# A change to a kernel

A Trainium2 kernel in raw Bass. Each change is traced through the code before it is run; then its result is given, and at the end why.

## The inputs

From the reference program:

~~~python
D_MODEL = 2048
BATCH = 1
SEQ = 512
DEPTH = 1
MEM_LEN = 256
EPS = 1e-6
HG_HEADS = 6
HG_DK = 128
HG_DV = 128
HG_WIDTH = HG_HEADS * HG_DK
HG_CHUNK = 64
DIL_GROUPS = ((128, 1), (512, 4), (2048, 16))
DIL_HEADS_PER_GROUP = 4
DIL_HEADS = DIL_HEADS_PER_GROUP * len(DIL_GROUPS)
DIL_HEAD_DIM = 64
DIL_WIDTH = DIL_HEADS * DIL_HEAD_DIM
DIL_QBLOCK = 128
ALIBI_MAX = 8.0
MEM_HEADS = 4
MEM_HEAD_DIM = 128
MEM_WIDTH = MEM_HEADS * MEM_HEAD_DIM
N_BRANCH = 3
MIX_WIDTH = HG_WIDTH + DIL_WIDTH + MEM_WIDTH
N_IN = 5 * HG_WIDTH + 3 * DIL_WIDTH + MEM_WIDTH + N_BRANCH * D_MODEL
PEER_HEADS = 8
PEER_NKEYS = 128
PEER_N_EXPERTS = PEER_NKEYS * PEER_NKEYS
PEER_HALF = 128
PEER_QDIM = 2 * PEER_HALF
PEER_TOPK = 16
PEER_TBLOCK = 64
kernel_name = "hybrid_hgrn2_dilated_mem_peer_encoder"
_drawn_inputs = setup_inputs
def setup_inputs(seed: int = 0) -> dict:
    key = jax.random.key(seed)
    ks = jax.random.split(key, 20)
    f32 = jnp.float32
    def nrm(k, shape, scale):
        return jax.random.normal(k, shape, f32) * scale
    D = D_MODEL
    return {
        "x": nrm(ks[0], (BATCH, SEQ, D), 1.0),
        "mem": nrm(ks[1], (BATCH, MEM_LEN, D), 1.0),
        "g_mix": 1.0 + nrm(ks[2], (DEPTH, D), 0.02),
        "w_in": nrm(ks[3], (DEPTH, D, N_IN), D ** -0.5),
        "b_gate": nrm(ks[4], (DEPTH, N_BRANCH * D), 0.02),
        "lb_fwd_logits": nrm(ks[5], (DEPTH + 1, HG_WIDTH), 0.1),
        "lb_bwd_logits": nrm(ks[6], (DEPTH + 1, HG_WIDTH), 0.1),
        "g_hgrn": 1.0 + nrm(ks[7], (DEPTH, HG_DV), 0.02),
        "w_mem_kv": nrm(ks[8], (DEPTH, D, 2 * MEM_WIDTH), D ** -0.5),
        "g_mem": 1.0 + nrm(ks[9], (DEPTH, D), 0.02),
        "w_up": nrm(ks[10], (DEPTH, MIX_WIDTH, D), MIX_WIDTH ** -0.5),
        "w_out": nrm(ks[11], (DEPTH, D, D), D ** -0.5),
        "g_ffn": 1.0 + nrm(ks[12], (DEPTH, D), 0.02),
        "w_peer_q": nrm(ks[13], (DEPTH, D, PEER_HEADS * PEER_QDIM), D ** -0.5),
        "peer_sub_keys": nrm(ks[14], (DEPTH, 2, PEER_NKEYS, PEER_HALF), PEER_HALF ** -0.5),
        "peer_u": nrm(ks[15], (DEPTH, PEER_N_EXPERTS, D), D ** -0.5),
        "peer_v": nrm(ks[16], (DEPTH, PEER_N_EXPERTS, D), 0.5),
        "g_final": 1.0 + nrm(ks[17], (D,), 0.02),
    }
def setup_inputs(seed=0):
    import zlib
    import numpy as np
    out = dict(_drawn_inputs(seed))
    spreads = {}
    factors = {'b_gate': 5.08, 'g_hgrn': 14.327, 'g_mem': 7.655, 'g_final': 7.988, 'g_ffn': 3.147}
    for name, (base, spread) in spreads.items():
        noise = np.random.default_rng([zlib.crc32(name.encode()), seed]).standard_normal(out[name].shape)
        drawn = base * np.exp(spread * noise) if base else spread * noise
        out[name] = __import__('jax').numpy.asarray(drawn.astype(out[name].dtype))
    for name, factor in factors.items():
        out[name] = (out[name] * factor).astype(out[name].dtype)
    return out
~~~

## The kernel

This version passes the check below. Parts that the changes do not touch are left out, as marked.

~~~python
from contextlib import ExitStack
import concourse.bass as bass
from concourse import mybir
ALU = mybir.AluOpType
ACT = mybir.ActivationFunctionType
F32 = mybir.dt.float32
F32R = mybir.dt.float32r
U32 = mybir.dt.uint32
I32 = mybir.dt.int32
AX_X = mybir.AxisListType.X
P = 128
D = 2048
KT = D // P
T = 512
TT = T // P
MEM = 256
MT = MEM // P
EPS = 1e-6
# ... lines 19 to 44 left out
C_UP = C_H + HG * N_H
C_OUT = C_UP + KT
C_PQ = C_OUT + KT
# ... lines 48 to 62 left out
C_ID, C_ONE, C_DM = 0, P, 2 * P
# ... lines 64 to 74 left out
class Steps:
    def __init__(self, sem, names, base=0):
        self.sem, self.names, self.n = sem, list(names), len(names)
        self.where = {s: k + 1 for k, s in enumerate(self.names)}
        self.base, self.next = base, 0
        assert len(self.where) == self.n
    def done(self, instruction, name):
        assert self.names[self.next % self.n] == name, (self.names[self.next % self.n], name)
        self.next += 1
        instruction.then_inc(self.sem, 1)
    def at(self, name, it=0):
        return it * self.n + (self.base + self.where[name])
    def wait(self, eng, name, it=0):
        eng.wait_ge(self.sem, self.at(name, it))
    def wait_iterations(self, eng, it):
        eng.wait_ge(self.sem, it * self.n + self.base)
# ... lines 91 to 97 stand in the diff
        return act, dve
    return act, dve + xn + (lo if r == 1 else [])
def mem_names():
    u = [(h, tt) for h in range(MH) for tt in range(TT)]
    pe = [f"vt{h}" for h in range(MH)] + [f"sc{h}{tt}" for h, tt in u[:2]]
    for k, (h, tt) in enumerate(u):
# ... lines 104 to 107 left out
    def steps(names, k):
        return [f"{s}{u[k][0]}{u[k][1]}" for s in names] if k < len(u) else []
    dve += steps(("mx", "nm"), 0) + steps(("mx", "nm"), 1) + steps(("rc", "sp"), 0)
    for k, (h, tt) in enumerate(u):
        dve += steps(("rc", "sp"), k + 1) + [f"ev{h}{tt}"] + ([f"ov{h - 1}"] if h and tt == 0 else [])
        dve += steps(("mx", "nm"), k + 2)
# ... lines 114 to 170 left out
def encoder_block_kernel(nc, x_t, mem_t, const, level_mask, params, sub_keys_t,
                         w_kv, w_in, w_up, w_out, w_pq, w_u, w_v, out_t):
    ctx = ExitStack()
    with ctx:
        def sb(name, shape, dt=F32):
            return ctx.enter_context(nc.sbuf_tensor(name, shape, dt))
        def sem(name):
            return ctx.enter_context(nc.semaphore(name))
# ... lines 179 to 202 left out
        small = sb("small", [P, 160])
        WA = 15400
        arena = sb("arena", [P, WA])
        ident = cst[:, C_ID:C_ID + P]
        ones = cst[:, C_ONE:C_ONE + P]
# ... lines 208 to 212 left out
        bank = [psum[:, b] for b in range(8)]
        y_sparse = psum[:, 4:8].rearrange("p a b -> p (a b)")
        acc = bank[0:2]
# ... lines 216 to 218 left out
        half_done = sem("half_done")
# ... lines 220 to 238 left out
        merged_lo = sem("merged_lo")
        xres_in = [sem(f"xres_in{b}") for b in range(2)]
        out_read = sem("out_read")
# ... lines 242 to 267 left out
        rows_in = [sem(f"rows_in{b}") for b in range(ROW_BUFS)]
        rows_added = sem("rows_added")
        sparse_saved = sem("sparse_saved")
# ... lines 271 to 277 stand in the diff
        mp, md, ma = (Steps(sem(f"mem_{e}"), n) for e, n in zip(("pe", "dve", "act"), mem_names()))
        dp, dd, da = (Steps(sem(f"dil_{e}"), n, b) for e, n, b in zip(("pe", "dve", "act"), dil_names(), (0, 1, 0)))
        hp, hd, ha = (Steps(sem(f"hg_{e}"), n, b) for e, n, b in zip(("pe", "dve", "act"), hg_names(), (0, 1, 0)))
# ... lines 281 to 287 left out
        def dil_scores(g):
            return bank[2] if g == 0 else bank[3][:, P * (g - 1):P * g]
        def dil_turned(g):
# ... lines 291 to 298 stand in the diff
                n *= k
            assert at + n <= WA, (at, shape)
            v = arena[:, at:at + n]
            names = "abcd"[:len(shape)]
            if len(shape) > 1:
                v = v.rearrange(f"p ({' '.join(names)}) -> p {' '.join(names)}",
                                **{k: s for k, s in zip(names[:-1], shape[:-1])})
            return v
        class Area:
            def __init__(self, at=0):
                self.at = at
            def __call__(self, *shape):
                v = carve(self.at, *shape)
                n = 1
                for k in shape:
                    n *= k
                self.at += n
                return v
        a = Area()
# ... lines 318 to 324 stand in the diff
        mlo = xlo[:, :, MEM:2 * MEM]
        a = Area()
        qm = a(MH, T)
        vm = a(MT, MH, P)
        pm = a(2, MEM)
# ... lines 330 to 332 left out
        kvm = carve(KT * T, N_KV, MEM)
# ... lines 334 to 366 left out
        xres = a(2, T)
# ... lines 368 to 399 left out
        rows = a(ROW_BUFS, D)
# ... lines 401 to 404 left out
        per_token = [tab[:, 4 * TD + P * k:4 * TD + P * k + P] for k in range(5)]
        v_index, act_index = (per_token[k].bitcast(U32) for k in range(2))
# ... lines 407 to 412 stand in the diff
        dzs, dw = (small[:, 16 + 4 * k:19 + 4 * k] for k in range(2))
        dmm, dz, drz = (small[:, 44 + k:45 + k] for k in range(3))
        hpar = small[:, 56:60]
        hdec = small[:, 60:68].rearrange("p (d t) -> p d t", d=2)
        bgc = small[:, 68:74].rearrange("p (u b) -> p u b", u=2)
        lbs = small[:, 80:160]
# ... lines 419 to 422 left out
        def _(sp):
            def stream(w, first):
# ... lines 425 to 427 left out
                with sp.Fori(skip // 4, w.shape[0] // 4) as i:
# ... lines 429 to 432 left out
            def stream_and_move(w, first, pieces):
                for n in range(w.shape[0]):
# ... lines 435 to 443 left out
            for w in (w_kv, w_in, w_up, w_out, w_pq, w_u, w_v):
                if any(w is x for x in (w_in, w_up, w_out)):
                    count = min(w.shape[0], 2 * NK - p)
# ... lines 447 to 450 left out
                m += w.shape[0]
            assert m == HALVES and p == 2 * NK
        @block.gpsimd
        def _(pool):
            def low_halves(first, end):
                with pool.Fori(first // 4, end // 4) as i:
# ... lines 457 to 459 left out
            def odd_tiles(r, src, his, lows):
                for k in range(1, KT, 2):
                    norm[r][0].wait(pool, f"hi{k}")
                    odd_low[r].done(nc.gpsimd.tensor_tensor(lows[:, k], src[:, k], his[:, k], ALU.subtract), f"lo{k}")
            low_halves(0, 4)
            odd_tiles(0, src_mem, mhi, mlo)
# ... lines 466 to 496 left out
        def _(act):
            A = nc.scalar
            def round_half(q, s, first=False):
                act.wait_ge(w_loaded[s], 16 * q + 16)
                if not first:
                    act.wait_ge(half_done, 4 * q + (s - 3))
                A.activation(whi[s][:], raw[s][:], ACT.Copy).then_inc(w_hi_made, 1)
            def ahead(n, i, per, part):
                m = 2 * n + 4 + part
                round_half(i * (per // 2) + m // 4, m % 4)
            def chunk_ready(n, i, per):
                act.wait_ge(half_done, i * (2 * per) + (2 * n + 2))
            for b in range(2):
                act.dma_start(src_mem[:, HT * b:HT * b + HT], mem_t[:, HT * b:HT * b + HT]).then_inc(mem_in[b], 16)
            act.dma_start(cst[:, 0:C_DM], const[:, 0:C_DM]).then_inc(consts_in, 16)
            act.dma_start(prm[:], params).then_inc(consts_in, 16)
            for b in range(2):
                act.dma_start(src_x[:, HT * b:HT * b + HT], x_t[:, HT * b:HT * b + HT]).then_inc(x_in[b], 16)
            act.dma_start(cst[:, C_DM:NCONST], const[:, C_DM:NCONST]).then_inc(masks_in, 16)
            act.dma_start(lmask[:], level_mask).then_inc(masks_in, 16)
            act.sem_inc(acc_free, 2)
            act.sem_inc(acc2_free, 2)
            for s_ in (*gate_out, dil_out, hg_out, *gelu_out, *gmat_out):
# ... lines 520 to 534 stand in the diff
                norm[r][1].wait(act, f"xn{k}")
                norm[r][0].done(A.activation(out, src, ACT.Copy), f"hi{k}")
            for k in range(KT):
# ... lines 538 to 554 stand in the diff
                if c == 5:
                    norm_root(1, T)
                ahead(c, 0, 2, 0)
                chunk_ready(c, 0, 2)
                A.activation(kvm[:, c], acc[c % 2][:, 0:MEM], ACT.Copy).then_inc(acc_free, 1)
                ahead(c, 0, 2, 1)
                if c < 4:
# ... lines 562 to 568 stand in the diff
            norm[1][1].wait(act, f"lo{KT - 1}")
            with act.Fori(0, N_MQ // 2) as i:
                for u in range(2):
                    ahead(C_MQ + u, i, 2, 0)
                    chunk_ready(C_MQ + u, i, 2)
                    A.activation(qm[:, 2 * i + u], acc[u][:], ACT.Copy).then_inc(acc_free, 1)
                    ahead(C_MQ + u, i, 2, 1)
            def gate_chunk_out(n, i, per, b, waited):
                act.wait_ge(gate_out[b], waited + 16)
                A.activation(gst[:, b], acc[n % 2][:], ACT.Copy).then_inc(acc_free, 1)
# ... lines 579 to 581 left out
            for h in range(MH):
                for tt in range(TT):
                    u = (h * TT + tt) % 2
                    md.wait(act, f"nm{h}{tt}")
                    ma.done(A.activation(pm[:, u], bank[2 + u][:, 0:MEM], ACT.Exp, bias=mxs[:, 2 + u:3 + u],
# ... lines 587 to 602 left out
            for i in range(DIL_S):
                first = C_D + i * N_D
                for c in range(N_DIL):
# ... lines 606 to 610 left out
                    A.activation(in_order(qkv[:, c // 3, c % 3]), by_class(acc[n % 2]), ACT.Copy,
                                 scale=0.125 if c < 3 else 1.0).then_inc(acc_free, 1)
                    ahead(n, 0, 2, 1)
                def exponentials(q):
                    u = q % 2
                    dd.wait(act, f"dd{q}", i)
                    da.done(A.activation(ded[u], ddd[u], ACT.Exp), f"ed{q}")
                    for g in range(3):
                        lo, hi = (P * v for v in key_tiles(g, TRIPLES[q][0]))
                        da.done(A.activation(pd[:, u, g, lo:hi], pd[:, u, g, lo:hi], ACT.Exp, bias=dnm[u][:, g:g + 1],
# ... lines 621 to 646 left out
            def hg_head(p, v, last=False):
# ... lines 648 to 650 left out
                for c in range(N_HGC - 1):
# ... lines 652 to 655 left out
                    if c == 0:
                        hd.wait_iterations(act, i)
                        A.activation(hq, a_[:], ACT.Copy).then_inc(acc_free, 1)
                    elif c == 1:
                        A.activation(hv, a_[:], ACT.Copy).then_inc(acc_free, 1)
                    else:
                        A.activation(hf[:, c - 2], a_[:], ACT.Sigmoid).then_inc(acc_free, 1)
# ... lines 663 to 667 left out
                for x in range(2 * N_HG_GATES + 2):
# ... lines 669 to 673 left out
                    if x == 1:
                        chunk_ready(n, p, per)
                        A.activation(hgt, acc[n % 2][:], ACT.Copy)
                        A.activation(hsg, acc[n % 2][:], ACT.Sigmoid).then_inc(acc_free, 1)
# ... lines 678 to 709 left out
                    if final:
                        for k in range(2):
                            mix_high(k)
                        hd.wait(act, "ms", i)
# ... lines 714 to 718 left out
                if not last:
                    hd.wait(act, "ms", i)
                    ha.done(A.activation(hr, hr, ACT.Sqrt), "sqrt")
                    hd.wait(act, "o2", i)
                    act.dma_start(mix_dram[HG + MH + i], hres).then_inc(hg_out, 16)
            def mix_high(k):
# ... lines 725 to 728 left out
                A.activation(xhi[:, k], mix_tile(k), ACT.Copy).then_inc(mix_hi, 1)
            with act.Fori(0, HG // 2 - 1) as p:
# ... lines 731 to 739 left out
            act.dma_start(xres[:, 0], x_t[:, 0]).then_inc(xres_in[0], 16)
            act.dma_start(skt, sub_keys_t).then_inc(sub_keys_in, 16)
            def merge_tile(u, i, last):
                if not last:
# ... lines 744 to 748 left out
                for b in range(3):
                    A.activation(gt[:, u, b], gt[:, u, b], ACT.Sigmoid, bias=bgc[:, u, b:b + 1]).then_inc(gates_made, 1)
                if not last:
                    ahead(C_UP + u, i, 2, 1)
            E2 = KT // 2 - 1
            with act.Fori(0, E2) as i:
# ... lines 755 to 759 left out
            for k in range(KT):
                up.wait(act, "a2", KT - 2 if k < KT - 1 else KT - 1)
                if k == 0:
                    act.wait_ge(half_done, 2 * C_OUT)
                A.activation(xhi[:, k], merged[:, k], ACT.Copy).then_inc(merged_hi, 1)
                if k == 1:
                    ahead(C_UP + 1, E2, 2, 1)
            def out_tile(u, i, last):
                if not last:
                    act.wait_ge(out_read, 2 * i + u + 2)
                    act.dma_start(xres[:, 1 - u], x_t[:, 2 * i + (u + 1)]).then_inc(xres_in[1 - u], 16)
                ahead(C_OUT + u, i, 2, 0)
                ahead(C_OUT + u, i, 2, 1)
# ... lines 773 to 779 stand in the diff
            out_tile(0, E2, False)
            sqrt_table()
            out_tile(1, E2, True)
            norm_root(2, T)
            act.wait_ge(half_done, 2 * C_PQ)
            for k in range(KT):
                norm_hi(2, y[:, k], k, xhi[:, k])
            norm[2][1].wait(act, f"lo{KT - 2}")
            odd_low[2].wait(act, f"lo{KT - 1}")
            def save_scores(u, i):
                act.wait_ge(score_done, 2 * i + (u + 1))
                A.activation(scores[:, :, 2 * i + u], bank[2 + u][:].rearrange("p (a b) -> p a b", a=TT), ACT.Copy)\
                    .then_inc(score_saved, 1)
            def query_chunk(u, i):
                chunk_ready(C_PQ + u, i, 2)
                A.activation(qpt[:, u], acc[u][:], ACT.Copy).then_inc(acc2_free, 1)
# ... lines 796 to 801 left out
            with act.Fori(1, PH) as i:
# ... lines 803 to 808 left out
            def expert_chunk(c, i, per, beside=None, after=None, staging=eg):
# ... lines 810 to 818 left out
                A.activation(staging[:, u], acc[n % 2][:], ACT.Gelu).then_inc(acc2_free, 1)
# ... lines 820 to 822 left out
            def expert_chunks(first, count, staging=eg):
                with act.Fori(0, count // 2) as i:
# ... lines 825 to 830 left out
            A.activation(sel[:, 2], sel[:, 2], ACT.Exp).then_inc(gate_exp, 1)
# ... lines 832 to 835 left out
            with act.Fori(0, NTB // 2) as i:
# ... lines 837 to 849 left out
            def hidden(s, k, half):
                act.wait_ge(hid_product, 8 * s + (k + 1))
                A.activation(xhi[:, 8 * half + k, 0:TD], htmp[:, k % 2], ACT.Copy).then_inc(hid_hi, 1)
# ... lines 853 to 875 left out
            def sub_block(s, par, prepare, more):
                for x in range(KT):
# ... lines 878 to 887 left out
                    if isinstance(s, int) and s == 15:
                        if x == 0:
                            act.wait_ge(rows_added, P)
                            for c in range(4):
                                A.activation(saved[:, T * c:T * c + T], bank[4 + c], ACT.Copy).then_inc(sparse_saved, 1)
# ... lines 893 to 899 stand in the diff
                    else:
                        round_half((s - par) * 4 + m // 4, m % 4)
            with act.Fori(0, 7) as i:
# ... lines 903 to 907 left out
            norm_root(3, T)
            for k in range(0, KT, 2):
                norm[3][1].wait(act, f"xn{k + 1}")
# ... lines 911 to 913 left out
        def _(dve):
            V = nc.vector
            for s_ in (dd.sem, hd.sem, tk.sem):
                dve.sem_inc(s_, 1)
# ... lines 918 to 933 stand in the diff
            sh = lbs[:, 0:24].rearrange("p (d l h) -> p d l h", d=2, l=2)
            ex = lbs[:, 24:48].rearrange("p (d l h) -> p d l h", d=2, l=2)
# ... lines 936 to 938 left out
            def pause(steps, after, name, it):
                steps.wait(dve, after, it)
                steps.done(V.memset(small[:, 76:77], 0.0), name)
# ... lines 942 to 947 left out
            for d in range(2):
                for l in range(2):
# ... lines 950 to 972 stand in the diff
                    dve.wait_ge(half_done, 2 * N_KV)
                    for k in range(KT):
# ... lines 975 to 977 left out
            norm_rest(0, src_mem, MEM, P_MEM, mhi, mlo)
            dve.wait_ge(lb_act, 1)
            for d in range(2):
                link(V.tensor_tensor(sm[:, d], ex[:, d, 0], ex[:, d, 1], ALU.add))
            link(V.reciprocal(sm, sm))
            for d in range(2):
# ... lines 984 to 990 stand in the diff
            norm_rest(1, src_x, T, P_MIX, xhi, xlo)
            for h in range(MH):
                mp.wait(dve, f"vt{h}")
                md.done(V.tensor_copy(vm[:, :, h, :], bank[4 + h % 2][:, 0:MEM].rearrange("p (a b) -> p a b", a=MT)),
# ... lines 995 to 1001 left out
            def mem_maximum(k):
                if k < len(units):
                    n, u = "%d%d" % units[k], k % 2
                    mp.wait(dve, f"sc{n}")
                    md.done(V.reduce_max(mxs[:, u:u + 1], bank[2 + u][:, 0:MEM], AX_X), f"mx{n}")
# ... lines 1007 to 1019 left out
            for k, (h, tt) in enumerate(units):
                mem_weights(k + 1)
                mp.wait(dve, f"pt{h}{tt}")
                md.done(V.tensor_copy(ptm[:, k % 2], bank[4 + k % 2][:, 0:MEM].rearrange("p (a b) -> p a b", a=MT)),
# ... lines 1024 to 1045 left out
            table_step(V.tensor_tensor(apart, place, ident, ALU.mult))
            table_step(V.reduce_sum(small[:, 78:79], apart, AX_X))
            table_step(V.tensor_scalar(apart, place, small[:, 78:79], None, ALU.subtract))
# ... lines 1049 to 1129 left out
            def hg_head(pair, v, last=False):
# ... lines 1131 to 1214 left out
                hd.done(V.tensor_scalar(hr, bank[7][:], 1.0 / P, EPS, ALU.mult, ALU.add), "ms")
# ... lines 1216 to 1218 left out
                ha.wait(dve, "sqrt", i)
                if last:
# ... lines 1221 to 1223 left out
                    hd.done(ins, "rcp")
                else:
                    hd.done(V.reciprocal(hr, hr), "rcp")
                hd.wait(dve, "rcp", i)
# ... lines 1228 to 1234 left out
            with dve.Fori(0, HG // 2 - 1) as pair:
# ... lines 1236 to 1243 left out
            def merged_low(k):
                dve.wait_ge(merged_hi, k + 1)
                V.tensor_tensor(xlo[:, k], merged[:, k], xhi[:, k], ALU.subtract).then_inc(merged_lo, 1)
            def merge_tile(u, i, last=False):
                j = 2 * i + u
                between = merged_low if last else (lambda k: None)
# ... lines 1250 to 1253 left out
                dve.wait_ge(half_done, 4 * i + (2 * C_UP + 2 * u + 1))
                up.done(V.tensor_tensor(merged[:, 2 * i + u], gt[:, u, 1], bk[1][:], ALU.mult), "m1")
                if last:
                    V.memset(nrm, 0.0).then_inc(summed[2], 1)
                dve.wait_ge(half_done, 4 * i + (2 * C_UP + 2 * u + 2))
# ... lines 1259 to 1265 left out
                up.done(V.tensor_tensor(merged[:, 2 * i + u], merged[:, 2 * i + u], umul[:, 0], ALU.add), "a1")
                between(4)
                up.wait(dve, "a1", j)
                up.done(V.tensor_tensor(merged[:, 2 * i + u], merged[:, 2 * i + u], umul[:, 1], ALU.add), "a2")
            with dve.Fori(0, KT // 2 - 1) as i:
                for u in range(2):
                    merge_tile(u, i)
            merge_tile(0, KT // 2 - 1)
# ... lines 1274 to 1288 stand in the diff
            with dve.Fori(0, PH) as i:
                dve.wait_ge(score_saved, 2 * i + 2 + 1)
                tk.wait_iterations(dve, i)
# ... lines 1292 to 1309 left out
                tk.done(V.tensor_tensor(cand, v16[:, :, 0].unsqueeze(3).broadcast_to([P, TT, TOPK, TOPK]),
                                        v16[:, :, 1].unsqueeze(2).broadcast_to([P, TT, TOPK, TOPK]), ALU.add), "cand")
# ... lines 1312 to 1327 left out
                tk.done(V.tensor_tensor(sel[:, 2, :, bass.ds(TOPK * i, TOPK)], best,
                                        best[:, :, 0:1].broadcast_to([P, TT, TOPK]), ALU.subtract), "sub")
# ... lines 1330 to 1335 left out
                for p, f in ((0, phif), (1, plof)):
                    tk.wait(dve, "lof", i)
                    tk.done(V.tensor_tensor(
                        eq.rearrange("p a b c -> p (a b) c"), f.rearrange("p a b -> p (a b)").unsqueeze(2).broadcast_to([P, TT * TOPK, TOPK]),
                        iota16.unsqueeze(1).broadcast_to([P, TT * TOPK, TOPK]), ALU.is_equal), f"eq{p}")
                    tk.wait(dve, f"eq{p}", i)
                    tk.done(V.tensor_tensor(eq2, eq, i16f[:, :, p].unsqueeze(2).broadcast_to([P, TT, TOPK, TOPK]),
# ... lines 1343 to 1351 left out
            V.tensor_tensor(e, e, brcp.unsqueeze(2).broadcast_to([P, TT * PH, TOPK]), ALU.mult).then_inc(gate_soft, 1)
# ... lines 1353 to 1411 left out
            dve.wait_ge(half_done, 2 * C_V - 1)
# ... lines 1413 to 1417 left out
            def add_row(e):
# ... lines 1419 to 1427 left out
                else:
                    dve.wait_ge(rows_added, e)
                    V.scalar_tensor_tensor(y_sparse, rows[:, e % ROW_BUFS], hid_sparse[:, e:e + 1], y_sparse,
                                           ALU.mult, ALU.add).then_inc(rows_added, 1)
            for s in range(16):
                for x in range(KT):
# ... lines 1434 to 1436 left out
                    dve.wait_ge(half_done, 2 * C_V + q + 1)
                    if s:
                        dve.wait_ge(y_added, q + 1 - KT)
                    if s == 15 and x == 0:
                        dve.wait_ge(sparse_turned, 1)
                        for k in range(KT):
                            ins = V.tensor_tensor(y[:, k, TD:T], y[:, k, TD:T],
                                                  y_sparse[:, P * k:P * k + P], ALU.add)
                        ins.then_inc(sparse_saved, 1)
                        dve.wait_ge(sparse_saved, 5)
                    V.tensor_tensor(y[:, x, 0:TD], y[:, x, 0:TD], bank[x % 4][:, 0:TD], ALU.add).then_inc(y_added, 1)
                    if s < 15 and x - 1 in PREPARED_AT:
# ... lines 1449 to 1455 stand in the diff
        def _(pe):
            M = nc.tensor
            def pe_loop(first, end):
                return nc.Fori(first, end, engines=bass.OrderedEngineSet([mybir.EngineType.PE]), hint_back_edge=True)
            def half(m, s, out, tiles, k0, first, last, his=xhi, los=xlo, ready=None, width=T):
                pe.wait_ge(w_lo_made, m + 1)
                for k in tiles:
                    if ready is not None:
                        ready(k0 + k)
                    h, l = (v[:, k0 + k] if width == T else v[:, k0 + k, 0:width] for v in (his, los))
                    f, e = first and k == tiles[0], last and k == tiles[-1]
                    M.matmul(out, whi[s][:, k], h, start=f, stop=False)
                    M.matmul(out, whi[s][:, k], l, start=False, stop=False)
                    ins = M.matmul(out, wlo[s][:, k], h, start=False, stop=e)
                return ins
            def chunk_half(n, i, per, x, width=T, halves=1, **operands):
                s = (2 * n + x) % 4
                ins = half(i * (2 * per) + (2 * n + x), s, acc[n % 2][:, 0:width], list(range(8)), 8 * x, x == 0,
                           x == 1, **operands)
                if halves:
                    ins.then_inc(half_done, halves)
            def first_pair(n, ready, **operands):
                for x, u, halves in ((0, 0, 1), (0, 1, 0), (1, 0, 2), (1, 1, 1)):
                    chunk_half(n + u, 0, 2, x, halves=halves, ready=None if u else ready, **operands)
            def take_acc(n, i, per):
# ... lines 1481 to 1496 stand in the diff
            def tiles_split(r):
# ... lines 1498 to 1504 stand in the diff
                if c == 1:
                    first_pair(0, tiles_split(0), width=MEM, his=mhi, los=mlo)
                for x in range(2 if c > 1 else 0):
                    chunk_half(c, 0, 2, x, MEM, his=mhi, los=mlo)
# ... lines 1509 to 1515 stand in the diff
                    first_pair(C_MQ, tiles_split(1))
                elif c > 1:
                    chunk(C_MQ + c, 0, 2)
            pe.wait_ge(acc_free, C_MG + 2)
            for h in range(MH):
                if h >= 2:
                    md.wait(pe, f"vm{h - 2}")
                for m in range(MT):
                    ins = M.transpose(bank[4 + h % 2][:, P * m:P * m + P], kvm[:, MH + h, P * m:P * m + P], ident)
                mp.done(ins, f"vt{h}")
            units = [(h, tt) for h in range(MH) for tt in range(TT)]
            def mem_scores(k):
# ... lines 1528 to 1530 left out
                mp.done(M.matmul(bank[2 + k % 2][:, 0:MEM], qm[:, h, P * tt:P * tt + P], kvm[:, h],
                                 start=True, stop=True), f"sc{h}{tt}")
            def mem_output(k):
# ... lines 1534 to 1537 left out
                for m in range(MT):
                    ins = M.matmul(bank[6 + h % 2][:, P * tt:P * tt + P], vm[:, m, h], ptm[:, k % 2, m],
# ... lines 1540 to 1543 left out
            for k, (h, tt) in enumerate(units):
# ... lines 1545 to 1553 left out
                for m in range(MT):
                    ins = M.transpose(bank[4 + u][:, P * m:P * m + P], pm[:, u, P * m:P * m + P], ident)
# ... lines 1556 to 1561 left out
            for i in range(DIL_S):
                first = C_D + i * N_D
                def scores_of(q):
                    tt, a_ = TRIPLES[q]
                    r = slice(64 * a_, 64 * a_ + 64)
                    for g in range(3):
# ... lines 1568 to 1570 left out
                        dp.done(M.matmul(dil_scores(g), qkv[r, 0, g, P * tt:P * tt + P], qkv[r, 1, g, lo:hi],
# ... lines 1572 to 1627 left out
            def hg_head(p, v):
# ... lines 1629 to 1640 left out
                for x in range(2 * N_HG_GATES + 2):
# ... lines 1642 to 1659 left out
                    if x == 10:
                        for d in range(2):
                            hd.wait(pe, f"ks{d}", i)
                            for k in range(3):
                                t0 = P * (k + d)
                                ins = M.transpose(bank[4 + d][:, P * k:P * k + P], hkst[:, d, t0:t0 + P], ident)
                            hp.done(ins, f"kt{d}")
                    if x == 11:
                        for d in range(2):
                            hd.wait(pe, f"et{d}", i)
                            for k in range(3):
                                ins = M.matmul(bank[6 + d][:, P * k:P * k + P], hkn[:, d, k], hvn[:, k + d],
                                               start=True, stop=True)
                            hp.done(ins, f"u{d}")
                    if x == 12:
                        hd.wait(pe, "sb0", i)
                        for tt in range(TT):
                            o = bank[6][:, P * tt:P * tt + P]
                            cols = slice(P * tt, P * tt + P)
                            if tt:
                                M.matmul(o, hst[:, 0, tt - 1], hqs[:, 0, cols], start=True, stop=False)
                            if tt < TT - 1:
                                M.matmul(o, hst[:, 1, tt], hqs[:, 1, cols], start=(tt == 0), stop=False)
                            ins = M.matmul(o, hvn[:, tt], ham[:, tt], start=False, stop=True)
                        hp.done(ins, "o")
                    if x == 13:
                        ha.wait(pe, "sq", i)
                        hp.done(M.matmul(bank[7][:], ones, hosq, start=True, stop=True), "nm")
# ... lines 1688 to 1691 left out
            def merge_half(u, i, x, halves=1, ready=None):
# ... lines 1693 to 1701 left out
                if halves:
                    ins.then_inc(half_done, halves)
            for x, u, halves in ((0, 0, 1), (0, 1, 0), (1, 0, 2), (1, 1, 1)):
                merge_half(u, 0, x, halves, None if u else lambda k: pe.wait_ge(mix_lo, k + 1))
            with pe.Fori(1, KT // 2) as i:
# ... lines 1707 to 1709 left out
            up.wait(pe, "m3", KT - 2)
            first_pair(C_OUT, lambda k: pe.wait_ge(merged_lo, k + 1))
            with pe.Fori(1, KT // 2) as i:
# ... lines 1713 to 1719 stand in the diff
                pe.wait_ge(acc2_free, 2 * i + (u + 3))
                if u or not isinstance(i, int):
                    pe.wait_ge(score_saved, 2 * i + u)
                for tt in range(TT):
                    ins = M.matmul(bank[2 + u][:, P * tt:P * tt + P], qpt[:, u, P * tt:P * tt + P], skt[:, u],
# ... lines 1725 to 1730 left out
            with pe.Fori(1, PH) as i:
# ... lines 1732 to 1737 left out
            def expert_chunks(first, count):
                with pe.Fori(0, count // 2) as i:
# ... lines 1740 to 1754 left out
            for k in range(3):
                for tt in range(TT - 1):
                    ins = M.transpose(bank[4 + k][:, P * tt:P * tt + P], sel[:, k, tt], ident)
# ... lines 1758 to 1760 left out
            with pe_loop(0, NTB // 2) as i:
                for c in range(8):
                    n = C_U + first + c
                    take_acc2(n, i, 8)
                    for x in range(2):
# ... lines 1766 to 1769 left out
                        for k in range(4):
                            slot = 4 * (q % 2) + k
                            ins = M.matmul(bank[2 + k // 2][:, 2 * P * (k % 2):2 * P * (k % 2) + 2 * P], oh_i[:, slot],
# ... lines 1773 to 1776 left out
            def sub_block_products(s, par):
                first = isinstance(s, int) and s == 0
                for x in range(KT):
# ... lines 1780 to 1783 left out
                    if isinstance(s, int) and s == 15 and x == 2:
                        pe.wait_ge(sparse_saved, 4)
                        for k in range(KT):
                            ins = M.transpose(y_sparse[:, P * k:P * k + P], saved[:, P * k:P * k + P], ident)
                        ins.then_inc(sparse_turned, 1)
                    m = KT * s + (2 * C_V + x)
                    half(m, (2 * C_V + x) % 4, bank[x % 4][:, 0:TD], list(range(8)), 8 * par, True, True, width=TD,
                         ready=(lambda k: pe.wait_ge(hid_lo, k + 1)) if first and x == 0 else None)\
                        .then_inc(half_done, 1)
            sub_block_products(0, 0)
            sub_block_products(1, 1)
            with pe_loop(1, 7) as i:
                for par in range(2):
# ... lines 1797 to 1803 stand in the diff
    c = np.zeros((P, NCONST), np.float32)
    c[:, C_ID:C_ID + P] = np.eye(P)
    c[:, C_ONE:C_ONE + P] = 1
    gap = np.arange(DMW)[None, :] - 3 * P - np.arange(P)[:, None]
    for g, dil in enumerate(DILATIONS):
        ok = (gap % dil == 0) & (np.abs(gap) <= REACH * dil)
        c[:, C_DM + g * DMW:C_DM + (g + 1) * DMW] = np.where(ok, np.abs(gap), 1e32)
    s = np.ones((TT, P + 1))
# ... lines 1812 to 1819 left out
    for l, L in enumerate(LEVELS):
# ... lines 1821 to 1823 left out
def kernel(**inputs):
# ... lines 1825 to 1833 left out
    def halves(w):
        n = w.shape[1] // P
        return np.ascontiguousarray(w.reshape(2, HT, P, n, P).transpose(3, 0, 2, 1, 4)).reshape(2 * n, P, HT, P)
    w_in = a["w_in"][0]
    hg = w_in[:, :5 * HG * P].reshape(D, 5, HG, P)
    dil = w_in[:, 5 * HG * P:5 * HG * P + 18 * P].reshape(D, 3, 3, 2, P)
    mq = w_in[:, 5 * HG * P + 18 * P:5 * HG * P + 18 * P + MH * P]
    gates = w_in[:, 5 * HG * P + 18 * P + MH * P:].reshape(D, N_GATE, P)
    g = N_MEM_GATES
    order = [mq, gates[:, :g].reshape(D, -1)]
    for s in range(DIL_S):
        order += [dil[:, :, :, s].reshape(D, -1), gates[:, g:g + N_DIL_GATES].reshape(D, -1)]
        g += N_DIL_GATES
    for h in range(HG):
        order += [hg[:, :, h].reshape(D, -1), gates[:, g:g + N_HG_GATES].reshape(D, -1)]
# ... lines 1849 to 1874 left out
~~~

## The check

Each version is built for the chip and then run in the instruction-level simulator with its race detector on. The run must end, and the outputs must be finite and agree with the reference within bounds. A version can fail by a data race, a semaphore race, a deadlock, NaN or inf, wrong values, a read of memory that it has not written, or a refusal by the build. The simulator fills memory that was never written with NaN and refuses most reads of bytes that still belong to an earlier tile.

## Change 1, to the kernel above

~~~diff
--- before.py
+++ after.py
@@ -91,7 +91,7 @@
 def norm_names(r):
     act = ["sqrt"] + [f"hi{k}" for k in range(KT)]
     xn, lo = [f"xn{k}" for k in range(KT)], [f"lo{k}" for k in range(KT)]
-    dve = ["ms", "rcp", "diag"]
+    dve = ["rcp"]
     if r in (0, 2):
         for k in range(0, KT, 2):
             dve += [xn[k], xn[k + 1], lo[k]]
@@ -271,7 +271,8 @@
         sparse_turned = sem("sparse_turned")
         squared = [sem(f"squared{r}") for r in range(4)]
         summed = [sem(f"squares_summed{r}") for r in range(4)]
-        column_sums = sem("column_sums")
+        norm_constants = sem("norm_constants")
+        means = sem("means_of_squares")
         norm = [tuple(Steps(sem(f"norm_{e}{r}"), n) for e, n in zip(("act", "dve"), norm_names(r)))
                 for r in range(4)]
         odd_low = {r: Steps(sem(f"norm_pool{r}"), [f"lo{k}" for k in range(1, KT, 2)]) for r in (0, 2)}
@@ -291,8 +292,14 @@
             return bank[4] if g == 0 else bank[7][:, P * (g - 1):P * g]
         def mix_tile(k):
             return early(k) if k < HT else hres if k == KT - 1 else late[:, k - HT]
-        def squares_of(r):
-            return nsq if r else nsq_mem
+        def square_slot(r, k, width):
+            if k < KT - 1 and r < 2:
+                return bank[2 + k % 4][:, 0:width]
+            return nsq[:, k % 2, 0:width]
+        def square_slots(r):
+            return 4 if r < 2 else 2
+        def norm_bank(r):
+            return bank[7 - r % 2]
         def carve(at, *shape):
             n = 1
             for k in shape:
@@ -318,7 +325,6 @@
         src_x = a(KT, T)
         src_mem = a(KT, MEM)
         nsq = a(2, T)
-        nsq_mem = nsq.rearrange("p a (b c) -> p (a b) c", c=MEM)
         a(2, T)
         nrm = a(T)
         mhi = xlo[:, :, 0:MEM]
@@ -407,6 +413,7 @@
         gate_sparse, act_sparse, hid_sparse = per_token[2:5]
         mxs = small[:, 0:8]
         rms = [small[:, 24 + TT * r:24 + TT * r + TT] for r in range(4)]
+        one_over_d, epsilon = small[:, 74:75], small[:, 75:76]
         dsl = small[:, 8:14]
         dmx, dnm, ddd, ded, dsum = ([small[:, 80 + 32 * u + 4 * k:83 + 32 * u + 4 * k] for u in range(2)]
                                     for k in range(5))
@@ -520,15 +527,17 @@
                 act.sem_inc(s_, 16)
             for s_ in (gates_made, score_saved):
                 act.sem_inc(s_, 1)
-            def square_tile(r, src, k):
-                ring = squares_of(r)
-                n = ring.shape[1]
-                if k >= n:
+            def square_tile(r, src, k, width):
+                n = square_slots(r)
+                if k >= n and not (r < 2 and k == KT - 1):
                     act.wait_ge(summed[r], k - n + 1)
-                A.activation(ring[:, k % n], src[:, k], ACT.Square).then_inc(squared[r], 1)
+                A.activation(square_slot(r, k, width), src[:, k], ACT.Square).then_inc(squared[r], 1)
             def norm_root(r, width):
-                norm[r][1].wait(act, "ms")
-                norm[r][0].done(A.activation(rms[r][:, 0:width // P], rms[r][:, 0:width // P], ACT.Sqrt), "sqrt")
+                act.wait_ge(means, 2 * r + 1)
+                if r == 0:
+                    act.wait_ge(norm_constants, 2)
+                norm[r][0].done(A.activation(rms[r][:, 0:width // P], norm_bank(r)[:, 0:width // P], ACT.Sqrt,
+                                             bias=epsilon), "sqrt")
             def sqrt_table():
                 A.activation(small[:, 77:78], ones[:, 0:1], ACT.Sqrt)
             def norm_hi(r, src, k, out):
@@ -538,17 +547,17 @@
                 if k % HT == 0:
                     round_half(0, k // HT, first=True)
                     act.wait_ge(mem_in[k // HT], 16)
-                square_tile(0, src_mem, k)
+                square_tile(0, src_mem, k, MEM)
             act.wait_ge(consts_in, 32)
             sqrt_table()
-            norm_root(0, MEM)
             for s in range(2, 4):
                 round_half(0, s, first=True)
+            norm_root(0, MEM)
             for k in range(KT):
                 norm_hi(0, src_mem[:, k], k, mhi[:, k])
             act.wait_ge(lb_dve, 6)
             A.activation(lbs[:, 24:48], lbs[:, 0:24], ACT.Exp).then_inc(lb_act, 1)
-            act.wait_ge(summed[0], KT)
+            act.wait_ge(summed[0], KT - 1)
             norm[0][1].wait(act, f"lo{KT - 2}")
             odd_low[0].wait(act, f"lo{KT - 1}")
             for c in range(N_KV):
@@ -562,7 +571,7 @@
                     for k in range(4 * c, 4 * c + 4):
                         if k % HT == 0:
                             act.wait_ge(x_in[k // HT], 16)
-                        square_tile(1, src_x, k)
+                        square_tile(1, src_x, k, T)
                 if c >= 5:
                     for k in range((0, 6, 11)[c - 5], (6, 11, KT)[c - 5]):
                         norm_hi(1, src_x[:, k], k, xhi[:, k])
@@ -773,7 +782,7 @@
                 act.wait_ge(summed[2], 2 * i + u + 1)
                 act.wait_ge(out_read, 2 * i + u + 3)
                 act.dma_start(res_dram[2 * i + u], y[:, 2 * i + u]).then_inc(residual_out, 16)
-                A.activation(nsq[:, u], y[:, 2 * i + u], ACT.Square).then_inc(squared[2], 1)
+                A.activation(square_slot(2, u, T), y[:, 2 * i + u], ACT.Square).then_inc(squared[2], 1)
             with act.Fori(0, E2) as i:
                 for u in range(2):
                     out_tile(u, i, False)
@@ -893,7 +902,7 @@
                         if x < KT - 4:
                             round_half((2 * C_V + KT * s + x + 4) // 4, (x + 4) % 4)
                         act.wait_ge(y_added, KT * s + x + 1)
-                        square_tile(3, y, x)
+                        square_tile(3, y, x, T)
                     elif isinstance(s, int):
                         m = 2 * C_V + KT * s + x + 4
                         round_half(m // 4, m % 4)
@@ -918,16 +927,17 @@
             dve.sem_inc(gmat_saved, 2)
             dve.sem_inc(up.sem, 2 * len(UP))
             dve.sem_inc(out_read, 2)
+            V.memset(one_over_d, 1.0 / D).then_inc(norm_constants, 1)
+            V.memset(epsilon, EPS).then_inc(norm_constants, 1)
             def sum_tile(r, k, width):
                 dve.wait_ge(squared[r], k + 1)
-                ring = squares_of(r)
                 if k == 0:
-                    V.tensor_copy(nrm[:, 0:width], ring[:, 0]).then_inc(summed[r], 1)
+                    V.tensor_copy(nrm[:, 0:width], square_slot(r, 0, width)).then_inc(summed[r], 1)
                 else:
                     dve.wait_ge(summed[r], k)
-                    V.tensor_tensor(nrm[:, 0:width], nrm[:, 0:width], ring[:, k % ring.shape[1]], ALU.add)\
+                    V.tensor_tensor(nrm[:, 0:width], nrm[:, 0:width], square_slot(r, k, width), ALU.add)\
                         .then_inc(summed[r], 1)
-            for k in range(KT):
+            for k in range(KT - 1):
                 sum_tile(0, k, MEM)
             dve.wait_ge(consts_in, 32)
             lgt = prm[:, P_LBF:P_LBF + 24].rearrange("p (d l h) -> p d l h", d=2, l=2)
@@ -950,23 +960,17 @@
                     link(V.tensor_tensor(sh[:, d, l], lgt[:, d, l], mx[:, d], ALU.subtract))
             def norm_rest(r, src, width, gcol, his=None, lows=None):
                 na_, nd_ = norm[r]
-                b = bank[7 - r % 2]
+                b = norm_bank(r)[:, 0:width]
                 n = width // P
-                dve.wait_ge(column_sums, 2 * r + 1)
-                nd_.done(V.tensor_scalar(rms[r][:, 0:n], b[:, 0:n], 1.0 / D, EPS, ALU.mult, ALU.add), "ms")
                 na_.wait(dve, "sqrt")
                 nd_.done(V.reciprocal(rms[r][:, 0:n], rms[r][:, 0:n]), "rcp")
-                nd_.wait(dve, "rcp")
-                for tt in range(n):
-                    ins = V.tensor_scalar(nrm[:, P * tt:P * tt + P], ident, rms[r][:, tt:tt + 1], None, ALU.mult)
-                nd_.done(ins, "diag")
-                dve.wait_ge(column_sums, 2 * r + 2)
+                dve.wait_ge(means, 2 * r + 2)
                 def lo(k):
                     na_.wait(dve, f"hi{k}")
                     nd_.done(V.tensor_tensor(lows[:, k], src[:, k], his[:, k], ALU.subtract), f"lo{k}")
                 for k in range(KT):
                     nd_.done(V.scalar_tensor_tensor(src[:, k], src[:, k], prm[:, gcol + k:gcol + k + 1],
-                                                    b[:, 0:width], ALU.mult, ALU.mult), f"xn{k}")
+                                                    b, ALU.mult, ALU.mult), f"xn{k}")
                     if r in odd_low and k % 2:
                         lo(k - 1)
                 if r == 1:
@@ -984,7 +988,7 @@
                 link(V.tensor_tensor(lbt[:, :, 2 * d], ex[:, d, 0], sm[:, d], ALU.mult))
             for d in range(2):
                 link(V.tensor_scalar(lbt[:, :, 2 * d + 1], lbt[:, :, 2 * d], -1.0, 1.0, ALU.mult, ALU.add))
-            for k in range(KT):
+            for k in range(KT - 1):
                 sum_tile(1, k, T)
             dve.wait_ge(x_in[0], 16)
             dve.wait_ge(x_in[1], 16)
@@ -1274,15 +1278,20 @@
             merge_tile(1, KT // 2 - 1, True)
             for k in range(5, KT):
                 merged_low(k)
-            with dve.Fori(0, KT // 2) as i:
-                for u in range(2):
-                    dve.wait_ge(xres_in[u], 16 * i + 16)
-                    dve.wait_ge(half_done, 4 * i + (2 * C_OUT + 2 * u + 2))
-                    dve.wait_ge(merged_lo, KT)
-                    V.tensor_tensor(y[:, 2 * i + u], xres[:, u], acc[u][:], ALU.add).then_inc(out_read, 1)
+            def residual_tile(u, i, last=False):
+                dve.wait_ge(xres_in[u], 16 * i + 16)
+                dve.wait_ge(half_done, 4 * i + (2 * C_OUT + 2 * u + 2))
+                dve.wait_ge(merged_lo, KT)
+                V.tensor_tensor(y[:, 2 * i + u], xres[:, u], acc[u][:], ALU.add).then_inc(out_read, 1)
+                if not last:
                     dve.wait_ge(squared[2], 2 * i + (u + 1))
                     dve.wait_ge(summed[2], 2 * i + (u + 1))
-                    V.tensor_tensor(nrm, nrm, nsq[:, u], ALU.add).then_inc(summed[2], 1)
+                    V.tensor_tensor(nrm, nrm, square_slot(2, u, T), ALU.add).then_inc(summed[2], 1)
+            with dve.Fori(0, KT // 2 - 1) as i:
+                for u in range(2):
+                    residual_tile(u, i)
+            residual_tile(0, KT // 2 - 1)
+            residual_tile(1, KT // 2 - 1, True)
             dve.wait_ge(out_read, KT + 2)
             dve.wait_ge(residual_out, 16 * KT)
             norm_rest(2, y, T, P_FFN, xhi, xlo)
@@ -1449,7 +1458,7 @@
                         low_part(s + 1, PREPARED_AT.index(x - 1), (s + 1) % 2)
                     for e in rows_added_at(q):
                         add_row(e)
-                    if s == 15:
+                    if s == 15 and x < KT - 1:
                         sum_tile(3, x, T)
             norm_rest(3, y, T, P_FIN)
         @block.tensor
@@ -1481,16 +1490,21 @@
                 pe.wait_ge(acc_free, i * per + (n + 1))
             def take_acc2(n, i, per):
                 pe.wait_ge(acc2_free, i * per + (n - C_PQ + 1))
-            def column_sum(r, width, steps):
-                pe.wait_ge(summed[r], steps)
+            def mean_of_squares(r, width, sums):
+                last = square_slot(r, KT - 1, width)
+                pe.wait_ge(summed[r], sums)
+                pe.wait_ge(squared[r], KT)
                 for tt in range(width // P):
-                    ins = M.matmul(bank[7 - r % 2][:, tt:tt + 1], nrm[:, P * tt:P * tt + P], ones[:, 0:1],
+                    for s, part in enumerate((nrm, last)):
+                        ins = M.matmul(norm_bank(r)[:, tt:tt + 1], part[:, P * tt:P * tt + P], one_over_d,
+                                       start=(s == 0), stop=(s == 1))
+                ins.then_inc(means, 1)
+            def spread(r, width):
+                norm[r][1].wait(pe, "rcp")
+                for tt in range(width // P):
+                    ins = M.matmul(norm_bank(r)[:, P * tt:P * tt + P], rms[r][:, tt:tt + 1].broadcast_to([P, P]), ident,
                                    start=True, stop=True)
-                ins.then_inc(column_sums, 1)
-            def spread(r, width):
-                norm[r][1].wait(pe, "diag")
-                M.matmul(bank[7 - r % 2][:, 0:width], ones, nrm[:, 0:width], start=True, stop=True)\
-                    .then_inc(column_sums, 1)
+                ins.then_inc(means, 1)
             def chunk(n, i, per, ready=None):
                 for x in range(2):
                     chunk_half(n, i, per, x, ready=ready)
@@ -1498,7 +1512,8 @@
                 return lambda k: (odd_low[r] if r in odd_low and k % 2 else norm[r][1]).wait(pe, f"lo{k}")
             pe.sem_inc(gmat_done, 2)
             pe.wait_ge(consts_in, 32)
-            column_sum(0, MEM, KT)
+            pe.wait_ge(norm_constants, 2)
+            mean_of_squares(0, MEM, KT - 1)
             spread(0, MEM)
             for c in range(N_KV):
                 take_acc(c, 0, 2)
@@ -1509,7 +1524,7 @@
                     if c == 5 and x == 0:
                         spread(1, T)
                 if c == 4:
-                    column_sum(1, T, KT)
+                    mean_of_squares(1, T, KT - 1)
             for c in range(N_MQ):
                 take_acc(C_MQ + c, 0, 2)
                 if c == 1:
@@ -1713,7 +1728,7 @@
                 for u in range(2):
                     pe.wait_ge(out_read, 2 * i + (u + 1))
                     chunk(C_OUT + u, i, 2)
-            column_sum(2, T, KT + 1)
+            mean_of_squares(2, T, KT)
             spread(2, T)
             pe.wait_ge(sub_keys_in, 16)
             def scores_of(u, i):
@@ -1797,7 +1812,7 @@
                     sub_block_products(2 * i + par, par)
             sub_block_products(14, 0)
             sub_block_products(15, 1)
-            column_sum(3, T, KT)
+            mean_of_squares(3, T, KT - 1)
             spread(3, T)
 def _constants():
     import numpy as np
~~~

### Trace

1. Hunks in order.
 - norm_names: "dve" loses "ms" and "diag".
 - Semaphores: column_sums goes; norm_constants and means arrive.
 - Helpers: square_slot (PSUM banks 2 to 5 for r<2 and k<15, otherwise nsq[:, k%2]), square_slots, norm_bank (7,6,7,6).
 - nsq_mem goes. one_over_d and epsilon take small columns 74 and 75.
 - ACT: square_tile, norm_root, norm_root(0) moved below two roundings, wait summed[0] >= 15, callers given widths, out_tile's slot.
 - DVE: two memsets, sum_tile, 15 sums for r=0,1,3, norm_rest without ms and diag, residual_tile unrolled with its last add dropped.
 - PE: mean_of_squares, a new spread, call sites.

2. Step names. DVE issues "rcp", then xn/lo; norm_names gives ["rcp"] followed by the same pairs. For r=0: xn0, xn1, lo0, and `lo(k - 1)` runs at k=1. The assertion in done holds. ACT's list still starts with "sqrt". No printed wait names norm "ms" or "diag"; the waits on "ms" that remain are on hd.

3. Constants. Columns 74:75 and 75:76 sit between bgc (68:74) and the pause cell 76:77; 77 is the table scratch, 78 a sum, lbs starts at 80. Nothing printed overlaps them, though lines 419 to 422 and others are left out. Both memsets increment norm_constants on DVE. PE waits for 2 before its first mean, ACT waits for 2 in norm_root(0). Later rounds on each engine inherit that. Written before read.

4. Squares for r=0. ACT writes bank 2+k%4: k=0 to bank 2, k=3 to bank 5, k=4 to bank 2 after summed[0] >= 1, k=14 to bank 4 after summed >= 11 (tile 10, the earlier bank 4 tile, summed). k=15 goes to nsq[:, 1, 0:256] with no wait. DVE's sum k waits squared >= k+1 and reads nrm plus one PSUM tile. The Trainium skill's PSUM page allows VectorE only one tensor input from PSUM; here it is exactly one. ACT's output is fp32, 4 bytes, so the write rule is kept. Could ACT and DVE collide in a bank? A bank is rewritten only after its sum completed, and is read only after its square completed. They never meet.

5. Squares for r=1. ACT's k=0 to 3 have no wait on summed[1]. Are r=0's reads of banks 2 to 5 finished? `act.wait_ge(summed[0], KT - 1)` precedes the chunk loop, and 15 is the total number of r=0 sums. Closed. The chunk loop's accumulators are banks 0 and 1. k=15 rewrites nsq[:, 1]; PE's read of it for r=0 ended before means=1, which ACT waited for in norm_root(0). Later PE users of banks 2 to 5 (vt, sc) follow PE's wait summed[1] >= 15, so all DVE reads are over.

6. mean_of_squares. PE waits summed >= 15 and squared >= 16. Per tt it does nrm with start, then nsq[:, 1] with stop, into column tt. Each start clears the bank's bits, but the previous column's group is already complete, and only bits are cleared, not data. So column tt holds (sum of 15 tiles + the last tile)/2048. Operands are SBUF [128,128] and [128,1], output [128,1] in PSUM. The increment is on the last matmul, and the tensor page says matmuls complete in program order. Good for both widths, n=2 and n=4.

7. norm_root. ACT waits means >= 2r+1 and reads norm_bank(r)[:, 0:n] with bias epsilon [128,1]: sqrt(mean + EPS), the former value. rms[r] lies in columns 24 to 39, and DVE's reciprocal waits for "sqrt". PE is stopped on "rcp" for r=0,2,3; for r=1 it runs chunk 5 into bank 1 while ACT reads bank 6. No bank is shared.

8. spread. lhsT = a column broadcast to [128,128], so out[m,n] = sum over k of rms[k]·ident[k,n] = rms[n] on every partition, the same as ones times the diagonal. The stationary's later dimension has step 0; the skill states element steps for those dimensions, and partition comes from dim 0, which steps normally. The Trainium skill does not say a zero step is refused here. Four starts into disjoint columns accumulate nothing. Overwriting columns that ACT read is safe: PE's "rcp" wait follows "sqrt". DVE waits means >= 2r+2, total 8 by the end, all from PE.

9. Reuse of nrm. DVE's first write for r=1 follows norm_rest(0), which waited means >= 2, past PE's reads. The r=2 memset and the r=3 copy are likewise behind means 4 and 6. With diag gone, no DVE write lands between mean and spread.

10. Overwrite of sources. xn writes src while ACT's last square could still read it: before, a DVE sum waited on it. Now DVE waits means, and PE waited squared >= 16. Ordered. The same chain covers y in r=2 and r=3.

11. Counts for r=2. The memset gives summed[2]=1; tiles 0 to 14 raise it to 16. PE waits KT=16. ACT's tile j waits summed >= j+1: j=0 needs 1, j=7 needs 8, j=15 needs 16, reached by the add of tile 14. It then writes slot 1, last summed at tile 13. squared reaches 16. The last residual_tile waits for xres_in 128 and makes out_read 18, as the following wait wants. The loop of 7 plus two calls covers all 16 tiles.

12. r=3. n=2, so k=15 waits summed[3] >= 14, meaning tile 13 (slot 1) was summed. DVE sums x=0 to 14; PE waits 15 and 16. Bank 6 also belonged to y_sparse: its last DVE read precedes DVE's sums at s=15, which PE awaits. Safe.

13. Is there a cycle? For r=0 ACT delays norm_root only behind round_half(0,2) and (0,3) with first=True, which wait on weight loads alone. For r=1, PE's mean follows chunk 4; ACT's squares end in c=3. ACT's norm_root(1) opens c=5 and needs means 3; PE's spread after half (5,0) needs rcp, for which DVE needs that sqrt. ACT's copy of chunk 5 comes after. PE's take_acc(5) needs acc_free 6, that is four copies, made by c=3. No cycle.

14. Lifetime of nsq and nrm in the arena: in the first Area, nsq spans columns 12288 to 13311. Reuse by ACT after round 1 waits norm[1] lo15, which follows means 4. Arena sizes do not grow.

15. Nothing followed to a failure. The riskiest access is ACT's first r=1 square into bank 2, closed by `act.wait_ge(summed[0], KT - 1)`; the remaining doubts are the zero-step stationary and unseen users of columns 74 and 75. The forecast is a pass.

Verdict before the run: it passes the check (chance of passing: 87 in 100).

### Result

The version passed the check.

## Why change 1 passed

A near version deadlocked:

~~~text
DeadlockException: Deadlock detected!
simulate(): machine quiescent with 7 timeline(s) still parked — deadlock:
  The program has branches, so an instruction said to be still to come may never run.
  Core 0: ACT is stuck at I-2882 (EventSemaphore, just before kernel.py:510): squares_summed0 (Sem184) is 15 and must be >= 16. Everything found on this core that adds to it has run; DVE I-6255 (TensorTensor, kernel.py:938) is the last in program order.
  Core 0: SP is stuck at I-20085 (FusedRegOps, just before kernel.py:438): w_lo_made (Sem105) is 4 and must be >= 5. PL I-1321 (TensorTensor, kernel.py:466) would add 1, but PL is stuck at it; 259 more instructions would add to it.
[cut]
~~~

From that version to this one:

~~~diff
--- before.py
+++ after.py
@@ -558,5 +558,5 @@
             act.wait_ge(lb_dve, 6)
             A.activation(lbs[:, 24:48], lbs[:, 0:24], ACT.Exp).then_inc(lb_act, 1)
-            act.wait_ge(summed[0], KT)
+            act.wait_ge(summed[0], KT - 1)
             norm[0][1].wait(act, f"lo{KT - 2}")
             odd_low[0].wait(act, f"lo{KT - 1}")
~~~

The easiest thing to break was the count of `summed[0]`. The change makes DVE add only tiles 0 to 14 (`for k in range(KT - 1): sum_tile(0, k, MEM)`), one increment each, so the semaphore ends at 15. The sixteenth square goes straight to PE in `mean_of_squares`. Every wait on that semaphore must therefore ask for at most 15. ACT's wait does: `act.wait_ge(summed[0], KT - 1)`, and so does PE's `mean_of_squares(0, MEM, KT - 1)`.

The near version left ACT's wait at `KT`. Its message says exactly that: `squares_summed0` is 15 and must be >= 16, everything that adds to it has run, and a DVE TensorTensor is the last. ACT stops before the `N_KV` loop, so its later roundings never come; SP's and Pool's stalls are likely consequences of this.

The order that wait gives, r=0 sums before ACT reuses banks 2 to 5 for r=1, already follows from `act.wait_ge(means, 2 * r + 1)` in `norm_root(0, MEM)`, because PE raises `means` only after `summed[0]` reached 15. So in the printed code the wait's value matters for liveness, not for ordering. The deciding rule comes from code and message: a wait above the total of all increments never ends.

The trace in hindsight. The forecast was right. Step 5 decided it: it quotes `act.wait_ge(summed[0], KT - 1)` and counts 15 as the total of the r=0 sums, the very count the near version missed. Step 11 and step 12 recount the r=2 and r=3 totals correctly: 16 for `summed[2]` with the memset, 15 for `summed[3]`. Step 5 credits the bank reuse to that wait alone; the `means` wait in `norm_root` orders it as well. The pass settles, for this check, two open doubts of step 15: the zero-step stationary operand in `spread` was accepted by builder and simulator, and unseen users of columns 74 and 75 of `small` did no detected harm. The zero step on a chip: not run.

To carry over. When a change moves the last term of a running sum to another engine, recount the semaphore's total increments and compare it with every wait on it, including waits on engines that use it only to order buffer reuse.
